# A change to a kernel

A Trainium2 kernel in raw Bass. Each change is traced through the code before it is run; then its result is given, and at the end why.

## The inputs

From the reference program:

~~~python
D_MODEL = 2048
BATCH = 1
SEQ = 256
DEPTH = 2
EPS = 1e-6
POOL_WINDOWS = (2, 4, 8, 16)
POOL_GROUPS = len(POOL_WINDOWS)
POOL_WIDTH = D_MODEL // 2
POOL_GC = POOL_WIDTH // POOL_GROUPS
DSA_HEADS = 16
DSA_HEAD_DIM = 64
DSA_WIDTH = DSA_HEADS * DSA_HEAD_DIM
IDX_HEADS = 16
IDX_DIM = 64
DSA_MAX_TOPK = 256
Q_BLOCK = 128
SWA_Q_HEADS = 32
SWA_KV_HEADS = 4
SWA_HEAD_DIM = 64
SWA_WIDTH = SWA_Q_HEADS * SWA_HEAD_DIM
WINDOW = 128
NUM_BUCKETS = 32
MAX_DISTANCE = 1024
BIAS_HEADS = 32
EVEN_SPLITS = (POOL_WIDTH, POOL_WIDTH,
               DSA_WIDTH, DSA_HEAD_DIM, DSA_HEAD_DIM,
               DSA_WIDTH,
               IDX_HEADS * IDX_DIM, IDX_DIM, IDX_HEADS)
EVEN_IN = sum(EVEN_SPLITS)
EVEN_OUT_IN = POOL_WIDTH + DSA_WIDTH
ODD_SPLITS = (SWA_WIDTH, SWA_KV_HEADS * SWA_HEAD_DIM, SWA_KV_HEADS * SWA_HEAD_DIM, SWA_WIDTH)
ODD_IN = sum(ODD_SPLITS)
DEPTH_2 = 1
N_HEADS = 8
HEAD_DIM = 128
ATTN_W = N_HEADS * HEAD_DIM
MOBA_BLOCK = 256
MOBA_TOPK = 3
LRU_CONV = 4
def setup_inputs(seed=0):
    out = dict(first_inputs(seed))
    for name, value in second_inputs(seed + 1).items():
        if name != "x":
            out[name + "_2"] = value
    return out
def setup_inputs(seed=0):
    import zlib
    import numpy as np
    out = dict(_drawn_inputs(seed))
    spreads = {}
    factors = {'even_norm': 2.721,
     'even_pool_scale': 5.976,
     'even_q_gain': 8.0,
     'even_k_gain': 8.0,
     'odd_norm': 8.0,
     'odd_q_gain': 8.0,
     'odd_k_gain': 8.0,
     'odd_sinks': 8.775,
     'norm_mix_g_2': 12.13,
     'gate_b_2': 30.915,
     'rel_table_2': 200.0,
     'lru_ba_2': 200.0,
     'lru_bx_2': 200.0,
     'norm_mlp_g_2': 110.139,
     'final_g_2': 21.78,
     'lru_conv_b_2': 64.0,
     'lru_lambda_2': 26.472,
     'w_attn_o_2': 7.786,
     'lru_conv_w_2': 8.0,
     'lru_wa_2': 8.0,
     'lru_wx_2': 8.0,
     'w_lru_o_2': 8.0}
    for name, (base, spread) in spreads.items():
        noise = np.random.default_rng([zlib.crc32(name.encode()), seed]).standard_normal(out[name].shape)
        drawn = base * np.exp(spread * noise) if base else spread * noise
        out[name] = jnp.asarray(drawn.astype(out[name].dtype))
    for name, factor in factors.items():
        out[name] = (out[name] * factor).astype(out[name].dtype)
    return out
~~~

## The kernel

This version passes the check below. Parts that the changes do not touch are left out, as marked.

~~~python
import math
from contextlib import ExitStack, contextmanager
import numpy as np
import concourse.bass as bass
from concourse import mybir
F32 = mybir.dt.float32
F32R = mybir.dt.float32r
ALU = mybir.AluOpType
ACT = mybir.ActivationFunctionType
AX_X = mybir.AxisListType.X
P = 128
T = 256
D = 2048
NT = D // P
HALF = NT // 2
# ... lines 16 to 18 left out
SUB = 1024
AHEAD = 4
BLK = 4 * P
DSA_HEADS, SWA_HEADS, MOBA_HEADS = 16, 32, 8
HD = 64
# ... lines 24 to 27 left out
ROWS = 384
LN1P_TERMS = 11
POOL_WINDOWS = (2, 4, 8, 16)
# ... lines 31 to 38 stand in the diff
L2_SILU = (25, 41, 56, 65)
L2_ORDER = ("q0", "q1", "g0", "q2", "g1", "q3", "g2", "g3")
L2_SUMS = (10, 20, 34, 52)
L2_VAR = (11, 21, 35, 52)
L2_ROOT = (11, 21, 35, 53)
L2_START = (13, 27, 41, 55)
L3_CONV, L3_GATES, L3_LRU, L3_SC = 28, 48, 59, 48
# ... lines 46 to 57 stand in the diff
class Count:
    def __init__(self, sem):
        self.sem, self.base, self.i, self.step = sem, 0, None, 0
    @property
    def value(self):
        return self.base if self.i is None else self.i * self.step + self.base
    def add(self, n=1):
        self.base += n
        return self.value
@contextmanager
def loop(eng, n, steps):
    starts = [c.base for c, _ in steps]
    with eng.Fori(0, n) as i:
        for c, step in steps:
            c.i, c.step = i, step
        yield i
    for (c, step), start in zip(steps, starts):
        assert c.base == start + step, (c.sem, c.base - start, step)
        c.base, c.i = start + n * step, None
class Attention:
# ... lines 78 to 85 left out
        blocks = [(h, kt) for h in range(4) for kt in range(self.units[u][1] + 1)]
# ... lines 87 to 98 left out
    def high_at(self, u):
        last = u == len(self.units) - 1
# ... lines 101 to 109 left out
BEFORE = {}
_u = _b = _p = _f = 0
for _a in (DSA, SWA, MOBA):
# ... lines 113 to 119 stand in the diff
    def fixed(name, shape, dt=F32):
        t = nc.alloc_sbuf_tensor_at(name, shape, dt, offset=place[0])
        place[0] += -(-4 * int(np.prod(shape[1:])) // 32) * 32
        assert place[0] <= nc.sbuf_usable_end, (name, place[0])
        return t
    def view(name, shape, offset, dt=F32):
        return nc.alloc_sbuf_tensor_at(name, shape, dt, offset=offset)
    with ExitStack() as ctx:
        def sem(name):
            return ctx.enter_context(nc.semaphore(name))
        X = fixed("X", [P, NT, T])
        RAW = fixed("RAW", [P, AHEAD, SUB])
        WH = fixed("WH", [P, AHEAD, SUB], F32R)
        WL = fixed("WL", [P, AHEAD, SUB], F32R)
        h_at = place[0]
        H2 = fixed("H2", [P, NT, 2, T], F32R)
        HH, HL = H2[:, :, 0, :], H2[:, :, 1, :]
        g_at = place[0]
        G2 = fixed("G2", [P, NT, 2, T], F32R)
        GH, GL = G2[:, :, 0, :], G2[:, :, 1, :]
        s_at = place[0]
        S = fixed("S", [P, 8 * HALF, T])
        small = fixed("small", [P, N_SMALL])
        ident = fixed("ident", [P, P])
# ... lines 144 to 149 stand in the diff
        pts = fixed("pts", [P, 2, 512])
        TF = fixed("TF", [P, 512])
        o_sb = fixed("o_sb", [P, 512])
# ... lines 153 to 163 left out
        def gunit(k):
            return g_at + 4 * UNIT * k
# ... lines 166 to 168 left out
        TABS = view("TABS", [33, 96], unit(7) + 4 * 3 * ROWS)
        SQTMP = view("SQTMP", [P, 2, T], pts_at)
        ONEHOT = view("ONEHOT", [33, 3, ROWS], unit(6))
# ... lines 172 to 183 left out
        K2 = view("K2", [P, 4, T], unit(4))
        V2 = view("V2", [P, 2, 2, P], unit(4) + 16 * T)
        KV2 = view("KV2", [P, 4, T], unit(5))
# ... lines 187 to 193 stand in the diff
        XC2 = view("XC2", [P, HALF, 2, T], gunit(2), F32R)
        XCH, XCL = XC2[:, :, 0, :], XC2[:, :, 1, :]
        LRU_I = view("LRU_I", [P, HALF, T], gunit(2))
        LRU_A = view("LRU_A", [P, HALF, T], gunit(3))
        LRU_A2 = view("LRU_A2", [P, HALF, T], pts_at)
# ... lines 199 to 208 stand in the diff
        GAIN = view("GAIN", [P, D], s_at + 4 * 48 * T)
        Y = view("Y", [P, 2, D], s_at + 4 * 16 * T)
        SQ_OUT = view("SQ_OUT", [P, 2 * ROUNDS, WIDE], h_at)
# ... lines 212 to 217 left out
        GP = ctx.enter_context(nc.psum_tensor("GP", [P, 2, 4, T], F32))
        LOG = ctx.enter_context(nc.psum_tensor("LOG", [P, 2, 512], F32))
        PT = ctx.enter_context(nc.psum_tensor("PT", [P, 4, P], F32))
        OP = ctx.enter_context(nc.psum_tensor("OP", [P, 512], F32))
# ... lines 222 to 228 left out
        hi_ready, lo_ready, subs_used = sem("hi_ready"), sem("lo_ready"), sem("subs_used")
        highs_used = sem("highs_used")
        psum_free, lo_taken = sem("psum_free"), sem("lo_taken")
        consts_in = sem("consts_in")
        gain_in, small_in, sq0_ready = sem("gain_in"), sem("small_in"), sem("sq0_ready")
        x_in_sem = [sem(f"x_in{k}") for k in range(4)]
        hh_ready, hl_ready = sem("hh_ready"), sem("hl_ready")
        gh_ready, gl_ready = sem("gh_ready"), sem("gl_ready")
        sq_ready, ssq_done = sem("sq_ready"), sem("ssq_done")
        var_ready, std_ready = sem("var_ready"), sem("std_ready")
        gate_ready = sem("gate_ready")
        dve_step, pool_step, act_step = sem("dve_step"), sem("pool_step"), sem("act_step")
        consts_set = sem("consts_set")
        rows_done, rows_copied, rows_stored = sem("rows_done"), sem("rows_copied"), sem("rows_stored")
        bias_in = [sem("bias_in0"), sem("bias_in1")]
        idx_ready, idx_free, relu_used = sem("idx_ready"), sem("idx_free"), sem("relu_used")
        score_ready, score_causal = sem("score_ready"), sem("score_causal")
        log_ready, log_free = sem("log_ready"), sem("log_free")
        max_ready, p_ready = sem("max_ready"), sem("p_ready")
        pt_ready, pt_taken, pv_done = sem("pt_ready"), sem("pt_taken"), sem("pv_done")
        o_ready, ot_ready, ot_taken, gated = sem("o_ready"), sem("ot_ready"), sem("ot_taken"), sem("gated")
# ... lines 250 to 264 stand in the diff
        block = ctx.enter_context(nc.Block())
        @block.sync
        def _(sp):
            for k in range(AHEAD):
                sp.dma_start(X[:, 4 * k:4 * k + 4, :], x_in[:, 4 * k:4 * k + 4, :]).then_inc(x_in_sem[k], 16)
                sp.dma_start(RAW[:, k, :], w_in[k]).then_inc(raw_full[k], 16)
            with sp.Fori(1, n_subs // AHEAD) as i:
                for k in range(AHEAD):
                    sp.wait_ge(lo_ready, AHEAD * i + (k + 1 - AHEAD))
                    sp.dma_start(RAW[:, k, :], w_in[AHEAD * i + k]).then_inc(raw_full[k], 16)
# ... lines 275 to 279 left out
            sp.wait_ge(out_done, 16 * 2 * ROUNDS)
        @block.tensor
        def _(pe):
            sub, blk = Count(subs_used), Count(psum_free)
# ... lines 284 to 293 left out
            def take_sub():
                pe.wait_ge(lo_ready, sub.value + 1)
                return sub.base % AHEAD
# ... lines 297 to 301 left out
            def gemm(R2, nkt=NT, k0=0, ready=None, tiles=None, tick=None):
                ps = halves_of(open_block())
                for group in [(j,) for j in range(nkt // 4)] if tick or ready or tiles is not None else [range(nkt // 4)]:
                    for i, j in enumerate(group):
                        if ready is not None:
                            done, before, step = ready
                            pe.wait_ge(done, before + step * (j + 1))
                        pe.wait_ge(hi_ready, sub.value + i + 1)
                        wh = WH[:, (sub.base + i) % AHEAD].rearrange("p (k n) -> p k n", k=4)
                        for k in range(4):
                            if tiles is not None:
                                pe.wait_ge(hl_ready, tiles + 4 * j + k + 1)
                            for n in range(2):
                                mm = pe.matmul(ps[:, n], wh[:, k, n * P:(n + 1) * P], R2[:, k0 + 4 * j + k],
                                               start=(j == 0 and k == 0), stop=False, skip_group_check=True)
                        mm.then_inc(highs_used, 1)
                    for j in group:
                        wl = WL[:, take_sub()].rearrange("p (k n) -> p k n", k=4)
                        for k in range(4):
                            for n in range(2):
                                mm = pe.matmul(ps[:, n, 1, :], wl[:, k, n * P:(n + 1) * P],
                                               R2[:, k0 + 4 * j + k, 0, :], start=False,
                                               stop=(4 * j + k == nkt - 1), skip_group_check=True)
                        mm.then_inc(subs_used, 1)
# ... lines 326 to 357 stand in the diff
                    if pairs[0] == 0:
                        halves.append(GP[:, open_block() % 2])
                    for j in pairs:
                        if b == 0 and j % 2 == 0:
                            pe.wait_ge(gl_ready, waits[j // 2])
                        slot = take_sub()
                        wh = WH[:, slot].rearrange("p (k n) -> p k n", k=2)
                        wl = WL[:, slot].rearrange("p (k n) -> p k n", k=2)
                        for k in range(2):
                            kt = tiles[2 * j + k]
                            for m in range(4):
                                c = slice(m * P, (m + 1) * P)
                                high, mm = three(halves[b][:, m], wh[:, k, c], wl[:, k, c], R2[:, kt],
                                                 start=(j == 0 and k == 0 and m % 2 == 0), stop=(j == 7 and k == 1))
                        high.then_inc(highs_used, 1)
                        mm.then_inc(subs_used, 1)
# ... lines 374 to 380 left out
            def ssq(n):
                pe.wait_ge(sq_ready, n + 1)
                pe.matmul(OP[:, 0:T], ones[:, :], SQACC[:, 0, :], start=True, stop=False)
                pe.matmul(OP[:, 0:T], ones[:, :], SQACC[:, 1, :], start=False, stop=True)\
                  .then_inc(ssq_done, 1)
            def transposes(src, wait, done, free):
                pe.wait_ge(*wait)
                if pt_free[0]:
                    pe.wait_ge(*pt_free[0])
                for b, ap in enumerate(src):
                    mm = pe.transpose(PT[:, b, :], ap, ident[:, :])
                mm.then_inc(done, 1)
                pt_free[0] = free
            def attend(a, tick, q_of, k_of, v_of):
                u0, bank0, pk0, f0 = BEFORE[a]
                L = LBUF[a]
# ... lines 397 to 508 left out
            def tick2(n):
# ... lines 510 to 512 left out
                if n == 4:
                    pe.wait_ge(once["ksq2"], 1)
                    pe.wait_ge(log_free, BEFORE[SWA][1])
                    for a in range(2):
                        r = slice(HD * a, HD * a + HD)
                        mm = pe.matmul(LOG[r, 0, :].rearrange("p (a t) -> p a t", a=2), ones[r, 0:HD],
# ... lines 519 to 525 left out
                if n in L2_SUMS:
# ... lines 527 to 529 left out
                    for qt in range(2):
                        for t in range(4):
                            c = 8 * qt + 2 * t
                            mm = by_halves(PT[:, 0, c:c + 2], SQ2[:, t, qt * P:(qt + 1) * P], pair[:, :],
                                           start=True, stop=True)
                    mm.then_inc(q2_summed, 1)
                    pt_free[0] = (q2_taken, j + 1)
            for b in range(16):
# ... lines 538 to 554 stand in the diff
                if half == 0:
                    pe.wait_ge(once["xc_lo"], 1)
# ... lines 557 to 560 left out
                slot = take_sub()
                for gate in range(2):
                    for n in range(4):
                        c = slice((4 * gate + n) * P, (4 * gate + n + 1) * P)
                        high, mm = three(gate_sums(gate, n), WH[:, slot, c], WL[:, slot, c], XC2[:, 4 * half + n],
                                   start=(n % 2 == 0), stop=True)
                high.then_inc(highs_used, 1)
                mm.then_inc(subs_used, 1)
                sub.add()
            for b in range(20):
# ... lines 571 to 584 stand in the diff
            gemm(H2, tiles=48)
            ssq(3)
            def turn(n):
# ... lines 588 to 590 left out
            for n in range(1, 8):
                gemm(H2)
                turn(n)
# ... lines 594 to 600 stand in the diff
        @block.scalar
# ... lines 602 to 608 stand in the diff
                    slot = sub.base % AHEAD
                    act.wait_ge(raw_full[slot], raw[slot].add(16))
                    if sub.i is not None or sub.base >= AHEAD:
                        act.wait_ge(highs_used, sub.value - (AHEAD - 1))
                    act.activation(WH[:, slot], RAW[:, slot], ACT.Copy).then_inc(hi_ready, 1)
                    sub.add()
                    if tick:
                        tick(j)
            def block_splits(tick=None, subs=4):
                splits(subs, tick)
                leave_low(subs)
            def leave_low(subs):
                act.wait_ge(subs_used, used.add(subs))
                if blk.base:
                    act.wait_ge(psum_free, blk.value)
                blk.add()
                act.activation(LO[:, :, :], halves_of(blk.base - 1)[:, :, 1, :], ACT.Copy).then_inc(lo_taken, 1)
            def wide_splits(n, tick=None):
                splits(n, tick)
                used.add(n)
                blk.add()
# ... lines 630 to 634 left out
            def h_hi(gain, t0, n, ready):
                act.wait_ge(*ready)
                for k in range(n):
                    act.activation(HH[:, bass.ds(t0 + k, 1), :], X[:, bass.ds(t0 + k, 1), :], ACT.Copy,
                                   scale=small[:, bass.ds(t0 + (SMALL[gain] + k), 1)]).then_inc(hh_ready, 1)
            def paired_residual_blocks(gain, tick):
                wide_splits(14, tick)
                first = (psum_free, blk.value)
# ... lines 643 to 651 left out
                used.add(4)
                blk.add()
                h_hi(gain, 8, 2, (psum_free, blk.value))
# ... lines 655 to 665 stand in the diff
                due = [(u, d, flush, a.units[u][0], a.units[u][1], f0 + a.n_flushes(u))
                       for u, d, flush in a.due(tick)]
                for u, d, flush, chunk, qt, fl in due:
                    if d - 5 in range(len(a.packs(u))):
# ... lines 670 to 673 left out
                        act.activation(pts[:, k % 2, :].rearrange("p (b q) -> p b q", b=4), PT[:, :, :],
                                       ACT.Copy).then_inc(pt_taken, 1)
                    if flush == 2:
                        act.wait_ge(ot_ready, fl + 1)
                        if fl:
                            act.wait_ge(gl_ready, FLUSHED[fl - 1])
# ... lines 680 to 780 left out
                if n in L2_ROOT:
                    root(q_var[:, 0, :], q_var[:, 1, :])
# ... lines 783 to 792 stand in the diff
            def lru_sigmoids(gate, half):
                dst, b = ((LRU_M, "ba"), (LRU_I, "bx"))[gate]
                for n in range(4):
                    t = 4 * half + n
                    ins = act.activation(dst[:, t, :], gate_sums(gate, n), ACT.Sigmoid, bias=col(b, t))
# ... lines 798 to 803 left out
            def tick3(n):
# ... lines 805 to 837 left out
                if n == L3_LRU + 6:
                    act.wait_ge(psum_free, L3_BLOCKS - 4)
                    act.activation(S[:, 32:40, :], S[:, 32:40, :], ACT.Gelu_apprx_tanh)\
                       .then_inc(once["gelu_ready"], 1)
                if n == L3_LRU + 17:
                    act.wait_ge(once["lru_ready"], 1)
                    act.activation(GH[:, 8:16, :], S[:, 32:40, :], ACT.Copy).then_inc(gh_ready, 1)
# ... lines 845 to 847 left out
            for b in range(20):
                block_splits(lambda j: tick3(4 * b + j))
                if 4 * b + 4 in (L3_GATES, L3_GATES + 8):
                    splits(1)
# ... lines 852 to 874 stand in the diff
                act.activation(GH[:, bass.ds(t0, 2), :], UT, ACT.Square)
                act.activation(UU, UT, ACT.Square).then_inc(gh_ready, 1)
            def take_turned(n):
                q, h = n // 2, n % 2
                act.wait_ge(xt_ready, n + 1)
                act.activation(XT[:, h, WIDE * q:WIDE * q + WIDE].rearrange("p (b t) -> p b t", b=4), PT[:, :, :],
                               ACT.Copy).then_inc(xt_taken, 1)
# ... lines 882 to 915 left out
        def _(dve):
# ... lines 917 to 921 left out
            def splits(n, tick=None):
                for j in range(n):
                    slot = sub.base % AHEAD
                    dve.wait_ge(hi_ready, sub.value + 1)
                    if sub.i is not None or sub.base >= AHEAD:
                        dve.wait_ge(subs_used, sub.value - (AHEAD - 1))
                    dve.tensor_tensor(WL[:, slot], RAW[:, slot], WH[:, slot].bitcast(F32), ALU.subtract)\
                       .then_inc(lo_ready, 1)
                    sub.add()
                    if tick:
                        tick(j)
            def step(ins):
                ins.then_inc(dve_step, 1)
                dve.wait_ge(dve_step, steps_n.add())
            def block_done(n):
                dve.wait_ge(subs_used, used.add(n))
                blk.add()
                return GP[:, (blk.base - 1) % 2]
            def whole(dst, n=4):
                used.add(n)
                dve.wait_ge(lo_taken, lo.add())
                blk.add()
                return dve.tensor_tensor(dst, halves_of(blk.base - 1)[:, :, 0, :], LO[:, :, :], ALU.add)
            def rs_of(n):
                return rs[:, None, :].to_broadcast([P, n, T])
            def times_rs(dst):
                step(whole(dst))
                dve.tensor_tensor(dst, dst, rs_of(2), ALU.mult).then_inc(psum_free, 1)
# ... lines 950 to 962 left out
            def token_norm(n):
                rsqrt(OP[:, 0:T], D, TF[:, 0:T], TF[:, T:], rs[:, :], (ssq_done, n + 1))
            def h_lo(gain, t0, n):
                for k in range(n):
                    s = bass.ds(t0 + k, 1)
                    dve.wait_ge(hh_ready, hh.add())
                    dve.scalar_tensor_tensor(out=HL[:, s, :], in0=X[:, s, :],
                                             scalar=small[:, bass.ds(t0 + (SMALL[gain] + k), 1)],
                                             in1=HH[:, s, :].bitcast(F32), op0=ALU.mult, op1=ALU.subtract)\
                       .then_inc(hl_ready, 1)
            def g_lo(dst, src, hi):
                dve.wait_ge(gh_ready, gh.add())
                dve.tensor_tensor(dst, src, hi.bitcast(F32), ALU.subtract).then_inc(gl_ready, 1)
# ... lines 976 to 981 left out
            def add_residual(t0):
                block_done(4)
                ps, s = halves_of(blk.base - 1), bass.ds(t0, 2)
                step(dve.tensor_tensor(X[:, s, :], ps[:, :, 0, :], X[:, s, :], ALU.add))
                dve.tensor_tensor(X[:, s, :], ps[:, :, 1, :], X[:, s, :], ALU.add).then_inc(psum_free, 1)
# ... lines 987 to 1000 left out
            def paired_residual_blocks(gain, tick):
# ... lines 1002 to 1012 left out
                h_lo(gain, 8, 2)
                for t0 in (10, 12, 14):
                    splits(3)
# ... lines 1016 to 1028 stand in the diff
                tf = TF[:, :].rearrange("p (b q) -> p b q", b=4)
                due = [(u, d, flush, a.units[u][0], a.units[u][1], f0 + a.n_flushes(u))
                       for u, d, flush in a.due(tick)]
# ... lines 1032 to 1187 left out
            def tick2(n):
# ... lines 1189 to 1204 left out
                if n in L2_VAR:
                    j = L2_VAR.index(n)
                    variance(PT[:, 0, 0:16], HD, q_var[:, 0, :], (q2_summed, j + 1))
                    dve.wait_ge(var_ready, std.base + 1)
# ... lines 1209 to 1216 left out
            for b in range(16):
                splits(4, lambda j: tick2(4 * b + j))
                name = L2_ORDER[b // 2]
# ... lines 1220 to 1230 stand in the diff
                    times_rs(S[:, bass.ds(8 * i + 2 * b, 2), :])
            def taps(dst, src, t, name, n, bias=None):
                w = col(name, HALF * (n - 1) + t)
                if bias is None:
                    ins = dve.tensor_scalar(dst, src, w, None, ALU.mult)
                else:
                    ins = dve.tensor_scalar(dst, src, w, col(bias, t), ALU.mult, ALU.add)
                for d in range(1, n):
                    step(ins)
                    ins = dve.scalar_tensor_tensor(out=dst[:, d:], in0=src[:, 0:T - d],
# ... lines 1241 to 1256 left out
            def softplus():
# ... lines 1258 to 1269 left out
                step(dve.scalar_tensor_tensor(out=acc, in0=acc, scalar=2.0, in1=y, op0=ALU.mult, op1=ALU.add))
                dve.tensor_scalar(SP8[:, 6, :], acc, -8.0, None, ALU.mult)
# ... lines 1272 to 1281 stand in the diff
                    ins = taps(XC[:, k // 2, :], S[:, 24 + k // 2, :], k // 2, "conv_w", 4, "conv_b")
                    if k == 14:
                        ins.then_inc(once["xc_ready"], 1)
# ... lines 1285 to 1314 left out
                if k == 16:
                    dve.wait_ge(once["gelu_ready"], 1)
                    dve.tensor_tensor(S[:, 32:40, :], S[:, 32:40, :], S[:, 24:32, :], ALU.mult)\
                       .then_inc(once["lru_ready"], 1)
                if k == 18:
                    g_lo(GL[:, 8:16, :], S[:, 32:40, :], GH[:, 8:16, :])
            for b, t0 in enumerate(8 * u + 2 * k for u in (3, 5, 6, 4, 2) for k in range(4)):
                splits(4, lambda j: tick3(4 * b + j))
                times_rs(S[:, t0:t0 + 2, :])
                if 4 * b + 4 in (L3_GATES, L3_GATES + 8):
                    splits(1)
                    used.add(1)
# ... lines 1327 to 1353 stand in the diff
                dve.scalar_tensor_tensor(out=UT, in0=UT, scalar=0.0, in1=rs_of(2), op0=ALU.max, op1=ALU.mult)\
                   .then_inc(psum_free, 1)
# ... lines 1356 to 1400 left out
        def _(pool):
            steps_n = Count(pool_step)
            def step(ins):
                ins.then_inc(pool_step, 1)
                pool.wait_ge(pool_step, steps_n.add())
# ... lines 1406 to 1460 left out
            load_biases(SWA, (0, 1))
            squares(1, lambda j: (psum_free, L1_BLOCKS - (5, 4, 2, 0)[j]))
# ... lines 1463 to 1468 stand in the diff
def buckets(max_distance):
    n = np.arange(T)
# ... lines 1471 to 1473 left out
def shape_constants():
# ... lines 1475 to 1483 left out
    const = np.zeros((P, P + 64), np.float32)
# ... lines 1485 to 1488 left out
def blocks(w, cols, wide=256, tiles=range(NT)):
    w = w[:, cols]
    k, n = w.shape
    w = w.reshape(k // P, P, n)[list(tiles)[:k // P]]
    per = SUB // wide
    w = w.reshape(k // (per * P), per, P, n // wide, wide).transpose(3, 0, 2, 1, 4)
    return w.reshape(-1, P, SUB)
# ... lines 1496 to 1498 left out
def weight_stream(a):
# ... lines 1500 to 1503 left out
    subs = [keys.reshape(4, 4, P, 256).transpose(0, 2, 1, 3).reshape(4, P, SUB)]
# ... lines 1505 to 1509 left out
    w = f["odd_w_in"]
    subs += [blocks(w, r(2048, 512))]
# ... lines 1512 to 1525 stand in the diff
    for g in range(4):
        subs += [up[g], blocks(f["w_mlp_down_2"][D * g:D * g + D], r(0, D), WIDE)]
    return np.concatenate(subs, axis=0)
def tiles(v):
    return np.asarray(v, np.float32).reshape(-1, P).T
def kernel(**a):
    import concourse.bacc as bacc
    from concourse.bass_utils import run_bass_kernel_spmd
    onehot, const = shape_constants()
    twice = lambda v: np.tile(np.asarray(v, np.float32).reshape(HD, 1), (2, 1))
    small = np.concatenate(
# ... lines 1537 to 1543 stand in the diff
    rel, rel2 = np.asarray(a["rel_bias"], np.float32), np.asarray(a["rel_table_2"], np.float32)
    tables = np.zeros((33, 96), np.float32)
    tables[0:32, 0:16], tables[0:32, 32:64], tables[0:32, 64:72] = rel[:, 0:16], rel, rel2
# ... lines 1547 to 1553 stand in the diff
    out = nc.dram_tensor("y_dram", [P, 2, D], F32, kind="ExternalOutput").ap()
    build(nc, *ins, out)
# ... lines 1556 to 1558 left out
~~~

## The check

Each version is built for the chip and then run in the instruction-level simulator with its race detector on. The run must end, and the outputs must be finite and agree with the reference within bounds. A version can fail by a data race, a semaphore race, a deadlock, NaN or inf, wrong values, a read of memory that it has not written, or a refusal by the build. The simulator fills memory that was never written with NaN and refuses most reads of bytes that still belong to an earlier tile.

## Change 1, to the kernel above

~~~diff
--- before.py
+++ after.py
@@ -31,8 +31,8 @@
 L1_PROJ = 1 + 20
 L1_BLOCKS = L1_PROJ + 2 + 2 + 4
 L2_BLOCKS = L1_BLOCKS + 18 + 2 + 4
-L3_BLOCKS = L2_BLOCKS + 32
-MIX_BLOCKS = L3_BLOCKS + 48
+L3_BLOCKS = L2_BLOCKS + 30
+MIX_BLOCKS = L3_BLOCKS + 24
 OUT_BLOCKS = MIX_BLOCKS + 8
 L1_INDEX, L1_QUERIES, L1_ATTEND, L1_POOL = 16, 32, 48, 80
 L1_SILU = (58, 65)
@@ -46,12 +46,13 @@
 L1_OUT_TILES = (8, 9, 10, 11, 0, 1, 2, 3, 4, 5, 6, 7, 12, 13, 14, 15)
 WIDE = 512
 ROUNDS = D // WIDE
+LAST_SUBS = 1
 WARM = 24
 SMALL = {}
 N_SMALL = 0
 for _name, _n in (("g_even", NT), ("g_odd", NT), ("g_mix", NT), ("g_mlp", NT),
                   ("pool_scale", HALF), ("dsa_q", 1), ("dsa_k", 1), ("swa_q", 1), ("swa_k", 1),
-                  ("gate_b", 3 * NT), ("conv_w", 4 * HALF), ("conv_b", HALF), ("ba", HALF),
+                  ("conv_w", 4 * HALF), ("conv_b", HALF), ("ba", HALF),
                   ("bx", HALF), ("lam", HALF), ("sc_w", 3 * HALF), ("sinks", SWA_HEADS)):
     SMALL[_name] = N_SMALL
     N_SMALL += _n
@@ -113,7 +114,7 @@
     BEFORE[_a] = (_u, _b, _p, _f)
     _n = len(_a.units)
     _u, _b, _p, _f = _u + _n, _b + _a.n_banks(_n), _p + _a.n_packs(_n), _f + _a.n_flushes(_n)
-def build(nc, x_in, w_in, small_in_dram, tables_in, onehot_in, const_in, final_in, out):
+def build(nc, x_in, w_in, small_in_dram, tables_in, onehot_in, const_in, final_in, gate_in, out):
     n_subs = w_in.shape[0]
     bias_rows = nc.dram_tensor("bias_rows", [DSA_HEADS + SWA_HEADS + MOBA_HEADS, ROWS], F32, kind="Internal")
     place = [-(-nc.sbuf_base // 64) * 64]
@@ -144,6 +145,7 @@
         ones = fixed("ones", [P, P])
         pair = fixed("pair", [P, 2])
         rs = fixed("rs", [P, T])
+        rs_tok = fixed("rs_tok", [P, 2])
         SQACC = fixed("SQACC", [P, 2, T])
         LO = fixed("LO", [P, 2, T])
         pts_at = place[0]
@@ -187,7 +189,6 @@
         KSQ2 = view("KSQ2", [P, 2, T], unit(5) + 16 * T)
         RK2 = view("RK2", [P, 2, T], unit(5) + 24 * T)
         SQ2 = view("SQ2", [P, 4, T], unit(7))
-        V3T = view("V3T", [P, HALF, T], gunit(0))
         V3 = view("V3", [P, 2, HALF, P], gunit(3))
         SC2 = view("SC2", [P, HALF, 2, T], unit(5), F32R)
         SCH, SCL = SC2[:, :, 0, :], SC2[:, :, 1, :]
@@ -199,10 +200,10 @@
         LRU_M = S[:, 24:32, :]
         XC = S[:, 56:64, :]
         SP8 = view("SP8", [P, 8, HALF], rq_at)
-        MIX = S[:, 0:16, :]
-        SG = S[:, 16:18, :]
-        MT = S[:, 20:22, :]
-        YT = S[:, 22:24, :]
+        MIX = view("MIX", [P, 2, D], s_at)
+        SG = view("SG", [P, 2, WIDE], s_at + 4 * 16 * T)
+        YT = view("YT", [P, 2, WIDE], s_at + 4 * 20 * T)
+        GATE_B = [view(f"GATE_B{k}", [P, D], s_at + 4 * t * T) for k, t in enumerate((24, 56, 48))]
         UT = S[:, 0:2, :]
         UU = S[:, 4:6, :]
         XT = view("XT", [P, 2, D], s_at + 4 * 32 * T)
@@ -250,15 +251,14 @@
         out_ready, out_done, last_squares = [sem("out_ready0"), sem("out_ready1")], sem("out_done"), sem("last_squares")
         xt_ready, xt_taken, gain_last, last_rs = sem("xt_ready"), sem("xt_taken"), sem("gain_last"), sem("last_rs")
         half_done, half_added = sem("half_done"), sem("half_added")
-        mix_ready = sem("mix_ready")
+        mix_ready, mix_turned = sem("mix_ready"), sem("mix_turned")
+        gate_b_in = [sem(f"gate_b_in{k}") for k in range(3)]
         q2_squared, q2_summed, q2_taken = sem("q2_squared"), sem("q2_summed"), sem("q2_taken")
         silu1, silu2, kv_head_ready = sem("silu1"), sem("silu2"), sem("kv_head_ready")
         once = {n: sem(n) for n in (
             "va_transposed", "va_taken", "ksq1", "ksq1_summed", "q1_squared", "q1_summed",
             "dsa_operands", "silu_pool", "pooled", "pooled_hi", "pooled_lo",
             "v2_transposed", "v2_taken", "ksq2", "ksq2_summed",
-            "v3_transposed0", "v3_transposed1", "v3_transposed2", "v3_transposed3",
-            "v3_taken0", "v3_taken1", "v3_taken2", "v3_taken3",
             "sc_ready0", "sc_hi0", "sc_lo0", "sc_ready1", "sc_hi1", "sc_lo1", "xc_ready", "xc_hi", "xc_lo", "abs_lam", "exp_lam",
             "sp_ready", "lru_taken", "decays", "a_squared", "m2_ready", "mult_ready", "gelu_ready",
             "lru_ready")}
@@ -326,32 +326,49 @@
                         sub.add()
                         if tick:
                             tick(j)
-            def by_token(first=None, last=False):
+            def by_token(R2=G2, n=8, k0=0, first=None, tiles=None, after={}, last=False):
                 ps = GP[:, open_block() % 2].rearrange("p (h n) t -> p h (n t)", h=2)
-                def held(g, h, w, j, k, start=False, stop=False):
-                    return pe.matmul(ps[:, h], g[:, 2 * j + k, h * P:(h + 1) * P], w[:, k],
+                def held(part, h, w, j, k, start=False, stop=False):
+                    return pe.matmul(ps[:, h], R2[:, k0 + 2 * j + k, part, h * P:(h + 1) * P], w[:, k],
                                      start=start, stop=stop, skip_group_check=True)
-                for j in range(8):
+                def highs(slot, j, h, k):
+                    w = WH[:, slot].rearrange("p (k n) -> p k n", k=2)
+                    held(0, h, w, j, k, start=(j == 0 and k == 0))
+                    return held(1, h, w, j, k)
+                def lows(slot, j, h):
+                    w = WL[:, slot].rearrange("p (k n) -> p k n", k=2)
+                    for k in range(2):
+                        mm = held(0, h, w, j, k, stop=(j == n - 1 and k == 1))
+                    return mm
+                for j in range(n - LAST_SUBS if last else n):
                     if first is not None:
                         pe.wait_ge(gl_ready, first + j)
                     pe.wait_ge(hi_ready, sub.value + 1)
-                    wh = WH[:, sub.base % AHEAD].rearrange("p (k n) -> p k n", k=2)
-                    wl = WL[:, sub.base % AHEAD].rearrange("p (k n) -> p k n", k=2)
-                    for turn in ((0,), (1,)) if last and j == 7 else ((0, 1),):
-                        for k in range(2):
-                            for h in turn:
-                                held(GH, h, wh, j, k, start=(j == 0 and k == 0))
-                                mm = held(GL, h, wh, j, k)
-                        if turn[-1]:
-                            mm.then_inc(highs_used, 1)
-                        take_sub()
-                        for h in turn:
-                            for k in range(2):
-                                mm = held(GH, h, wl, j, k, stop=(j == 7 and k == 1))
-                        if not turn[-1]:
-                            mm.then_inc(half_done, 1)
+                    for k in range(2):
+                        if tiles is not None:
+                            pe.wait_ge(hl_ready, tiles + 2 * j + k + 1)
+                        for h in range(2):
+                            mm = highs(sub.base % AHEAD, j, h, k)
+                    mm.then_inc(highs_used, 1)
+                    take_sub()
+                    for h in range(2):
+                        mm = lows(sub.base % AHEAD, j, h)
                     mm.then_inc(subs_used, 1)
                     sub.add()
+                    if j in after:
+                        after[j]()
+                if last:
+                    for h in range(2):
+                        for i in range(LAST_SUBS):
+                            j, slot = n - LAST_SUBS + i, (sub.base + i) % AHEAD
+                            pe.wait_ge(lo_ready, sub.value + i + 1)
+                            for k in range(2):
+                                highs(slot, j, h, k)
+                            mm = lows(slot, j, h)
+                            if h:
+                                mm.then_inc(subs_used, 1)
+                        if h == 0:
+                            mm.then_inc(half_done, 1)
             def gemm_pair(R2, tiles, waits, tick):
                 halves, n = [], 0
                 for b, pairs in ((0, range(6)), (1, range(6)), (0, (6, 7)), (1, (6, 7))):
@@ -538,17 +555,12 @@
                 gemm(H2, tick=lambda j: tick2(4 * b + j))
             gemm_pair(G2, range(NT), (8, 10, 12, 14), lambda n: tick2(64 + n))
             gemms(1, G2)
-            gemm(H2, tiles=32)
-            ssq(2)
-            for b in range(3):
-                gemm(H2)
+            by_token(H2, tiles=32, after={3: lambda: ssq(2)})
+            by_token(H2)
             gemms(2, H2)
             def tick3(n):
-                if n < 4:
-                    transposes([V3T[:, 4 * (n // 2) + t, (n % 2) * P:(n % 2 + 1) * P] for t in range(4)],
-                               (psum_free, L2_BLOCKS + 4), once[f"v3_transposed{n}"], (once[f"v3_taken{n}"], 1))
                 if n == MOBA.at[0]:
-                    pe.wait_ge(psum_free, L2_BLOCKS + 12)
+                    pe.wait_ge(psum_free, L2_BLOCKS + 10)
                 attend(MOBA, n, lambda h, qt: S[:, h, qt * P:(qt + 1) * P],
                        lambda h, nk: S[:, HALF + h, 0:nk], lambda h, kt: V3[:, kt, h, :])
             def lru_gates(half):
@@ -571,14 +583,19 @@
                 gemm(H2, tick=lambda j: tick3(4 * b + j))
                 if 4 * b + 4 in (L3_GATES, L3_GATES + 8):
                     lru_gates((4 * b + 4 - L3_GATES) // 8)
-            for B2, k0, ready in ((G2, 0, (gl_ready, 18)), (G2, HALF, (gl_ready, 19)),
-                                  (SC2, 0, (once["sc_lo1"], 1))):
-                pe.wait_ge(*ready)
-                with loop(pe, 4, [(sub, 3 * AHEAD), (blk, 4)]):
-                    for _ in range(2):
-                        gemm(H2)
-                        gemm(B2, nkt=HALF, k0=k0)
-            gemm(G2, ready=(gl_ready, 19, 2))
+            for B2, k0, ready in ((G2, 0, (gl_ready, 18)), (G2, HALF, (gl_ready, 19))):
+                with loop(pe, 4, [(sub, 3 * AHEAD), (blk, 2)]):
+                    by_token(H2)
+                    pe.wait_ge(*ready)
+                    by_token(B2, 4, k0)
+            def turn_mix(q, h):
+                transposes([MIX[:, h, WIDE * q + b * P:WIDE * q + (b + 1) * P] for b in range(4)],
+                           (mix_ready, q + 1), mix_turned, (gl_ready, 20 + 2 * q + h))
+            for q in range(ROUNDS):
+                by_token(H2, after={3 + 2 * h: lambda h=h: turn_mix(q - 1, h) for h in range(2)} if q else {})
+                pe.wait_ge(once["sc_lo1"], 1)
+                by_token(SC2, 4)
+            gemm(G2, ready=(gl_ready, 19, 2), tick=lambda j: turn_mix(3, j) if j < 2 else None)
             for b in range(3):
                 gemm(G2)
             gemms(1, G2)
@@ -594,7 +611,7 @@
             for g in range(4):
                 if g:
                     gemms(2, H2)
-                by_token(28 + 8 * g)
+                by_token(first=28 + 8 * g)
                 by_token()
                 by_token()
                 by_token(last=(g == 3))
@@ -602,7 +619,7 @@
         def _(act):
             sub, blk = Count(hi_ready), Count(psum_free)
             raw = [Count(raw_full[k]) for k in range(AHEAD)]
-            gr, var, mix, used = Count(gate_ready), Count(var_ready), Count(mix_ready), Count(subs_used)
+            var, used = Count(var_ready), Count(subs_used)
             rounds = [(sub, 16), (blk, 4), (used, 16)] + [(c, 16 * 4) for c in raw]
             def splits(n, tick=None):
                 for j in range(n):
@@ -655,11 +672,13 @@
                 for t0 in (10, 12, 14):
                     wide_splits(4)
                     h_hi(gain, t0, 2, (psum_free, blk.value))
+            def mix_hi(q, h):
+                act.wait_ge(mix_turned, 2 * q + h + 1)
+                act.activation(GH[:, 4 * q:4 * q + 4, h * P:(h + 1) * P], PT[:, :, :], ACT.Copy).then_inc(gh_ready, 1)
             def residual_blocks(gain):
-                with loop(act, 2, rounds) as i:
-                    for b in range(4):
-                        wide_splits(4)
-                        h_hi(gain, 8 * i + 2 * b, 2, (psum_free, blk.value))
+                for b in range(8):
+                    wide_splits(4, lambda j: mix_hi(3, j) if b == 0 and j < 2 else None)
+                    h_hi(gain, 2 * b, 2, (psum_free, blk.value))
             def attend(a, tick):
                 u0, _, pk0, f0 = BEFORE[a]
                 L = LBUF[a]
@@ -783,10 +802,11 @@
             for b in range(16):
                 block_splits(lambda j: tick2(4 * b + j))
             paired_residual_blocks("g_mix", lambda j: tick2(64 + j))
-            block_splits()
+            splits(4)
             token_root()
-            for b in range(3):
-                block_splits()
+            wide_splits(4)
+            used.add(4)
+            wide_splits(8)
             with loop(act, 2, rounds):
                 for _ in range(4):
                     block_splits()
@@ -852,23 +872,18 @@
                     used.add(1)
                     lru_subs.append(sub.base - AHEAD)
             sc_hi(1)
-            for branch in range(3):
-                last = branch == 2
-                steps = [(sub, 12), (blk, 4), (used, 12)] + [(c, 16 * 3) for c in raw] + [(mix, 2)] * last
-                with loop(act, 4, steps) as i:
-                    for b in range(2):
-                        block_splits()
-                        act.wait_ge(psum_free, blk.value)
-                        for k in range(2):
-                            t = 4 * i + (2 * b + k + SMALL["gate_b"] + NT * branch)
-                            ins = act.activation(SG[:, k, :], MT[:, k, :], ACT.Sigmoid,
-                                                 bias=small[:, bass.ds(t, 1)])
-                        ins.then_inc(gate_ready, 1)
-                        block_splits(subs=2)
-                        if last:
-                            t = bass.ds(4 * i + 2 * b, 2)
-                            act.wait_ge(mix_ready, mix.add())
-                            act.activation(GH[:, t, :], MIX[:, t, :], ACT.Copy).then_inc(gh_ready, 1)
+            def gates():
+                act.wait_ge(psum_free, blk.value)
+                act.activation(SG[:, :, :], SG[:, :, :], ACT.Sigmoid).then_inc(gate_ready, 1)
+            for branch in range(2):
+                with loop(act, 4, [(sub, 12), (blk, 2), (used, 12)] + [(c, 16 * 3) for c in raw]):
+                    wide_splits(8)
+                    gates()
+                    wide_splits(4)
+            for q in range(ROUNDS):
+                wide_splits(8, lambda j: mix_hi(q - 1, j // 2 - 1) if q and j in (3, 5) else None)
+                gates()
+                wide_splits(4)
             residual_blocks("g_mlp")
             def hidden_hi(t0):
                 act.wait_ge(psum_free, blk.value)
@@ -1016,13 +1031,15 @@
                     add_residual(t0)
                     splits(1)
                     h_lo(gain, t0, 2)
+            def mix_lo(q, h):
+                c = slice(h * P, (h + 1) * P)
+                g_lo(GL[:, 4 * q:4 * q + 4, c], PT[:, :, :], GH[:, 4 * q:4 * q + 4, c])
             def residual_blocks(gain):
-                with loop(dve, 2, adds + [(hh, 8)]) as i:
-                    for b in range(4):
-                        splits(3)
-                        add_residual(8 * i + 2 * b)
-                        splits(1)
-                        h_lo(gain, 8 * i + 2 * b, 2)
+                for b in range(8):
+                    splits(3, lambda j: mix_lo(3, j) if b == 0 and j < 2 else None)
+                    add_residual(2 * b)
+                    splits(1)
+                    h_lo(gain, 2 * b, 2)
             def attend(a, tick, scale, gate=None, mask=None):
                 u0, bank0, pk0, f0 = BEFORE[a]
                 L, B = LBUF[a], BBUF[a]
@@ -1220,11 +1237,21 @@
                 t0 = 4 * int(name[1]) + (NT if name[0] == "g" else 0) + 2 * (b % 2)
                 times_rs(S[:, t0:t0 + 2, :])
             paired_residual_blocks("g_mix", lambda j: tick2(64 + j))
-            for b in range(4):
-                splits(4)
-                if b == 0:
-                    token_norm(2)
-                times_rs(V3T[:, 2 * b:2 * b + 2, :])
+            splits(4)
+            token_norm(2)
+            diag = TF[:, 0:T].rearrange("p (h t) -> p h t", h=2)
+            step(dve.tensor_tensor(diag, rs[:, :].rearrange("p (h t) -> p h t", h=2),
+                                   ident[:, None, :].to_broadcast([P, 2, P]), ALU.mult))
+            step(dve.tensor_reduce(rs_tok[:, :], diag, AX_X, ALU.add))
+            splits(4)
+            for q in range(2):
+                if q:
+                    splits(8)
+                ps = block_done(8).rearrange("p (h n) t -> p h (n t)", h=2)
+                for h in range(2):
+                    ins = dve.tensor_scalar(V3[:, h, 4 * q:4 * q + 4, :].rearrange("p a d -> p (a d)"), ps[:, h],
+                                            rs_tok[:, h:h + 1], None, ALU.mult)
+                ins.then_inc(psum_free, 1)
             with loop(dve, 2, rounds) as i:
                 for b in range(4):
                     splits(4)
@@ -1272,10 +1299,6 @@
                 dve.tensor_scalar(SP8[:, 7, :], acc, 8.0, None, ALU.mult).then_inc(once["sp_ready"], 1)
             lam = col("lam", 0, HALF)
             def tick3(n):
-                if n < 4:
-                    dve.wait_ge(once[f"v3_transposed{n}"], 1)
-                    dve.tensor_copy(V3[:, n % 2, 4 * (n // 2):4 * (n // 2) + 4, :], PT[:, :, :])\
-                       .then_inc(once[f"v3_taken{n}"], 1)
                 attend(MOBA, n, lambda h, qt: MHD ** -0.5)
                 k = n - L3_CONV
                 if k in range(0, 16, 2):
@@ -1327,27 +1350,32 @@
             sc_product(1)
             sc_lo(1)
             dve.wait_ge(once["sc_lo1"], 1)
-            for branch in range(3):
-                last = branch == 2
-                steps = [(sub, 12), (used, 12), (blk, 4), (lo, 4), (steps_n, 2 if branch == 0 else 4), (gr, 2)]
-                steps += [(gh, 2)] * last
-                with loop(dve, 4, steps) as i:
-                    for b in range(2):
-                        mix = MIX[:, bass.ds(4 * i + 2 * b, 2), :]
-                        splits(4)
-                        times_rs(MT)
-                        splits(2)
-                        whole(YT, 2).then_inc(psum_free, 1)
-                        dve.wait_ge(psum_free, blk.value)
-                        dve.wait_ge(gate_ready, gr.add())
-                        if branch == 0:
-                            dve.tensor_tensor(mix, YT, SG, ALU.mult)
-                            continue
-                        step(dve.tensor_tensor(YT, YT, SG, ALU.mult))
-                        ins = dve.tensor_tensor(mix, mix, YT, ALU.add)
-                        if last:
-                            ins.then_inc(mix_ready, 1)
-                            g_lo(GL[:, bass.ds(4 * i + 2 * b, 2), :], mix, GH[:, bass.ds(4 * i + 2 * b, 2), :])
+            def mix_block(branch, q, tick=None):
+                c = bass.ds(WIDE * q, WIDE)
+                splits(8, tick)
+                ps = block_done(8).rearrange("p (h n) t -> p h (n t)", h=2)
+                for h in range(2):
+                    ins = dve.scalar_tensor_tensor(out=SG[:, h, :], in0=ps[:, h], scalar=rs_tok[:, h:h + 1],
+                                                   in1=GATE_B[branch][:, c], op0=ALU.mult, op1=ALU.add)
+                ins.then_inc(psum_free, 1)
+                splits(4)
+                ps = block_done(4).rearrange("p (h n) t -> p h (n t)", h=2)
+                dve.wait_ge(gate_ready, gr.add())
+                y = YT if branch else MIX[:, :, c]
+                for h in range(2):
+                    ins = dve.tensor_tensor(y[:, h], ps[:, h], SG[:, h, :], ALU.mult)
+                ins.then_inc(psum_free, 1)
+                if branch:
+                    dve.wait_ge(psum_free, blk.value)
+                    return dve.tensor_tensor(MIX[:, :, c], MIX[:, :, c], YT[:, :, :], ALU.add)
+            for branch in range(2):
+                dve.wait_ge(gate_b_in[branch], 16)
+                with loop(dve, 4, [(sub, 12), (used, 12), (blk, 2), (gr, 1)]) as i:
+                    mix_block(branch, i)
+            dve.wait_ge(gate_b_in[2], 16)
+            for q in range(ROUNDS):
+                mix_block(2, q, lambda j: mix_lo(q - 1, j // 2 - 1) if q and j in (3, 5) else None)\
+                    .then_inc(mix_ready, 1)
             residual_blocks("g_mlp")
             def hidden(t0):
                 step(whole(UT))
@@ -1463,6 +1491,9 @@
             load_biases(SWA, range(2, 8))
             squares(2, lambda j: (psum_free, L2_BLOCKS - (5, 4, 2, 0)[j]))
             load_biases(MOBA, (0, 1))
+            for k, done in enumerate(("lru_ready", "lru_ready", "sc_ready1")):
+                pool.wait_ge(once[done], 1)
+                pool.dma_start(GATE_B[k][:, :], gate_in[k:k + 1, :].to_broadcast([P, D])).then_inc(gate_b_in[k], 16)
             squares(3, lambda j: (psum_free, MIX_BLOCKS + 2 + 2 * j))
             pool.wait_ge(psum_free, OUT_BLOCKS)
             pool.dma_start(GAIN[:, :], final_in.to_broadcast([P, D])).then_inc(gain_last, 16)
@@ -1512,14 +1543,14 @@
     subs += [blocks(w, r((2560 if b[0] == "g" else 0) + BLK * int(b[1]), BLK)) for b in L2_ORDER]
     subs += [paired(blocks(f["odd_w_out"], r(0, 2 * BLK), BLK)), blocks(f["odd_w_out"], r(2 * BLK, 2 * BLK))]
     w = f["w_in_2"]
-    subs += [blocks(w, r(2048, 1024)), blocks(w, r(0, 2048))]
+    subs += [blocks(w, r(2048, 1024), WIDE), blocks(w, r(0, 2048))]
     xr, gr, sb, sc, sx = (blocks(w, r(3072 + 1024 * k, 1024)) for k in range(5))
     ga, gx = (f[n].reshape(2, 4, P, P).transpose(0, 2, 1, 3).reshape(2, P, 512) for n in ("lru_wa_2", "lru_wx_2"))
     gates = np.concatenate([ga, gx], axis=2)
     subs += [xr, sc, sx, gates[:1], gr[:8], gates[1:], gr[8:], sb]
     for k, n in enumerate(("w_attn_o_2", "w_lru_o_2", "w_sc_o_2")):
-        gates = blocks(w, r(8192 + D * k, D)).reshape(8, 4, P, SUB)
-        outs = blocks(f[n], r(0, D)).reshape(8, 2, P, SUB)
+        gates = blocks(w, r(8192 + D * k, D), WIDE).reshape(4, 8, P, SUB)
+        outs = blocks(f[n], r(0, D), WIDE).reshape(4, 4, P, SUB)
         subs += [np.concatenate([gates, outs], axis=1).reshape(-1, P, SUB)]
     subs += [blocks(f["w_out_2"], r(0, D))]
     up = blocks(f["w_mlp_up_2"], r(0, 4 * D)).reshape(4, 32, P, SUB)
@@ -1537,7 +1568,7 @@
         [tiles(a[n][0]) for n in ("even_norm", "odd_norm", "norm_mix_g_2", "norm_mlp_g_2")]
         + [tiles(a["even_pool_scale"][0])]
         + [twice(a[n][0]) for n in ("even_q_gain", "even_k_gain", "odd_q_gain", "odd_k_gain")]
-        + [tiles(a["gate_b_2"][0])] + [tiles(v) for v in a["lru_conv_w_2"][0]]
+        + [tiles(v) for v in a["lru_conv_w_2"][0]]
         + [tiles(a[n][0]) for n in ("lru_conv_b_2", "lru_ba_2", "lru_bx_2", "lru_lambda_2")]
         + [tiles(v) for v in a["sc_conv_w_2"][0]]
         + [np.broadcast_to(np.asarray(a["odd_sinks"][0], np.float32), (P, SWA_HEADS))], axis=1)
@@ -1547,7 +1578,8 @@
     tables[32] = 1.0
     x = np.asarray(a["x"], np.float32)[0].T.reshape(NT, P, T).transpose(1, 0, 2)
     arrays = {"x": x, "w": weight_stream(a), "small": small, "tables": tables, "onehot": onehot,
-              "const": const, "final": np.asarray(a["final_g_2"]).reshape(1, D)}
+              "const": const, "final": np.asarray(a["final_g_2"]).reshape(1, D),
+              "gates": np.asarray(a["gate_b_2"][0]).reshape(3, D)}
     arrays = {n + "_dram": np.ascontiguousarray(v, dtype=np.float32) for n, v in arrays.items()}
     nc = bacc.Bacc("TRN2", target_bir_lowering=False, num_devices=1)
     ins = [nc.dram_tensor(n, v.shape, F32, kind="ExternalInput").ap() for n, v in arrays.items()]
~~~

### Trace

1. Hunks in order.
 - Constants: `L3_BLOCKS = L2_BLOCKS + 30`, `MIX_BLOCKS = L3_BLOCKS + 24`; `LAST_SUBS = 1`; `gate_b` leaves `small`.
 - `build` gains `gate_in`. `rs_tok` [P,2] is new and V3T goes.
 - MIX, SG and YT become token-major views; MT goes; GATE_B gets three [P,2048] views at tiles 24, 56 and 48 of S.
 - Semaphores: `mix_turned` and `gate_b_in[3]` are added, the v3 ones go.
 - PE: `by_token` is generalised; V, gates and branch outputs go through it; `turn_mix` transposes MIX through PT.
 - ACT: `mix_hi`, `gates`, unrolled `residual_blocks`. DVE: `mix_lo`, `rs_tok`, V3 written directly, `mix_block`.
 - Pool: three gate-bias DMAs. Host: WIDE weight blocks and the `gates` array.

2. Do the block constants agree? V was 4 blocks and is 2; `gemms(2, H2)` covers 2048 columns, 8 blocks of 256; layer 3 has 20. 2+8+20 = 30. The mix has 3 branches x 4 rounds x 2 blocks = 24. MOBA's wait becomes L2_BLOCKS + 2 + 8, matching `+ 10`.

3. V projection. PE runs subs 0..3, then `ssq(2)`, then 4..7. DVE runs `splits(4)`, then `token_norm(2)`, which needs ssq_done 3. PE needs only lo of subs 0..3 before `ssq(2)`, so no cycle. ACT: `splits(4)`, `token_root()`, `wide_splits(4)`, `used.add(4)`, `wide_splits(8)`: 16 subs, used 16, blk 2. DVE: 4+4+8 splits, two `block_done(8)`, two psum_free. The wait `tiles + 2 * j + k + 1` runs 33..48, one per H2 tile.

4. `rs_tok`. `rs` holds the same token row on every partition because `ones` sums over them; multiplied by `ident` and reduced, partition p of column h gets rs[h*128+p]. TF is free once the steps of `token_norm` complete, and each new op is wrapped in `step`. V3 [P, h, head, 128] gets ps[:, h] of 512 columns = heads 4q..4q+3. The scalar is [P,1] SBUF with one PSUM input, which is legal.

5. `by_token(last=True)`: subs 0..6 take the ordinary path; sub 7 runs h=0 with half_done, then h=1 with subs_used. The missing `highs_used` would matter only to an ACT split four subs later, and none follows. The wait on lo_ready covers hi, since DVE waited hi_ready first.

6. Branch loops. PE has 8+4 subs and 2 blocks; ACT steps are (sub, 12), (blk, 2), (used, 12), raw 48 = 3 per slot x 16; DVE has (blk, 2), (gr, 1), used 8+4. `gates()` waits psum_free for the gate block, which DVE's second SG write increments; DVE then waits gate_ready before multiplying. SG is rewritten in the next round by DVE after its own multiply, and the wait `dve.wait_ge(psum_free, blk.value)` covers that multiply. In branch 0 no such wait follows, but the next round's SG write sits behind `block_done(8)`, and ACT's `gates()` waits for a later count.

7. Transposing MIX. Round q=1: PE sub 3, then `turn_mix(0, 0)`, mix_ready 1, set by DVE before its round-1 splits. ACT's tick at j=3 gives `mix_hi(0, 0)` (3//2-1 = 0), at j=5 gives h=1; DVE is the same; PE's `after` keys are 3 and 5. gl_ready goes 19 to 20, then 21; PT is released by `20 + 2 * q + h`. Last: q=3 is turned after subs 0 and 1 of the next gemm, which there waits 21 and 23; sub 2 waits 25, sub 3 waits 27, and both halves of q=3 give 26 and 27. No cycle, and `by_token(first=28)` still fits. ACT's read of PT precedes DVE's through gh_ready, so the bank is not shared at one time.

8. GATE_B addresses against live data. A tile of S is 4*T = 1024 bytes; each GATE_B is 4*2048 = 8192 bytes, 8 tiles. They take tiles 24..31, 56..63 and 48..55. Tiles 24..31 are LRU_M and 56..63 are XC; `lru_ready` comes from the multiply reading S[24:32], so the first two lie behind their last printed readers. What else occupies 48..55?

9. `SC2 = view("SC2", [P, HALF, 2, T], unit(5), F32R)` is 8*2*256*4 = 16384 bytes, sixteen tiles. The body of `unit` is left out; its sibling is `g_at + 4 * UNIT * k`, and LRU_I at `gunit(2)` followed by LRU_A at `gunit(3)`, 8192 bytes each within the 32768-byte G2, fits UNIT = 2048. With the same form on `s_at`, unit(5) is s_at + 40960, tile 40, so SC2 spans 40960..57344. GATE_B[2] spans 49152..57344: exactly SC2's tiles k = 4..7, both high and low parts.

10. Could `unit` place SC2 elsewhere? SC2 must survive until branch 2, while G2 holds the two other branch operands and H2 the norm. Tiles 0..23 hold MIX, SG and YT. Of tiles 24..63, only 32..47 would avoid all three GATE_B views, and 32..39 hold the gelu product until `g_lo(GL[:, 8:16, :], S[:, 32:40, :], ...)`. The stream writes units 5 and 6 as the short convolution's operands, so SC2 over units 5 and 6 fits the linear reading.

11. Is the DMA ordered against SC2's users? Pool waits `once["sc_ready1"]`, the product's signal, then issues the DMA into 48..55. ACT's `sc_hi(1)` stands behind that product and writes the high part of half 1; DVE's `sc_lo(1)` writes the low part. Their waits are left out, but sc_hi1 and sc_lo1 follow ready1 by name and by `dve.wait_ge(once["sc_lo1"], 1)`. Pool waits for neither, so DMA write and ACT/DVE writes on the same bytes have no order. Later PE reads SC2 in `by_token(SC2, 4)` after its wait for sc_lo1, while the DMA's gate_b_in[2] is awaited by DVE. Even in a lucky order, either the matmul operands or the bias rows are overwritten.

12. Remaining: the host order of 8 gate subs then 4 output subs per 512 columns matches PE; `small` and SMALL both drop gate_b; the `gates` array is last before `out`, matching the signature. SBUF growth is a few bytes of `rs_tok`, offset by 192 bytes fewer in `small`.

13. Weighing: counts and handshakes close. The overlap of GATE_B[2] with the upper half of SC2 does not; it depends on the unseen `unit`, which the layout pins strongly. The race detector should report the DMA write against the SC2 accesses before the wrong outputs are compared. Forecast: a data race.

Verdict before the run: it fails with a data race (chance of passing: 8 in 100).

### Result

The version failed with a data race.

~~~text
RaceCondition: Single-core race (core 0)
WRITE(SC2_97) without proper synchronization with prior op WRITE(GATE_B2_108) that updates gate_b_in2 to 16, but this WRITE only waited on gate_b_in2 >= 0. The prior op is SDMA packets on SWDGE queue 0 (qPoolDynamic) engines 0,1,2,3,4,5,6,7,8,9,10,11,12,13,14,15 (#19 on engine 0).
Prior Instruction I-20982 :  PL DMACopy wait:S[sc_ready1]>=1 out=[dt.float32@GATE_B2_108_set:[[2048, 128], [1, 2048]]] in=[dt.float32@gates_dram_set+4096:[[0, 128], [1, 2048]]] queue=qPoolDynamic mode=Copy oob_is_err=True cce_op=AluOpType.bypass single_packet=False ant_dge_precooked=False  update:S[gate_b_in2]+=16
Current Instruction I-14839 : ACT Activation wait:S[sc_ready1]>=1 out=[dt.float32r@SC2_97_set+2048:[[4096, 128], [512, 4], [1, 256]]] in=[dt.float32@S_55_set+5120:[[16384, 128], [1, 1024]], 0, 1, 0] func=ActivationFunctionType.Copy  update:S[sc_hi1]++1
~~~

## Trying a fix

Steps 9 to 11 found this fault: the prior write GATE_B2_108 is Pool's DMA into tiles 48..55, and ACT's SC2_97 write starts 2048 elements into SC2, at tile 48. Both wait only for sc_ready1. Both data sets must survive together, so the bias needs other tiles.

~~~diff
--- before.py
+++ after.py
@@ -204,5 +204,5 @@
         SG = view("SG", [P, 2, WIDE], s_at + 4 * 16 * T)
         YT = view("YT", [P, 2, WIDE], s_at + 4 * 20 * T)
-        GATE_B = [view(f"GATE_B{k}", [P, D], s_at + 4 * t * T) for k, t in enumerate((24, 56, 48))]
+        GATE_B = [view(f"GATE_B{k}", [P, D], s_at + 4 * t * T) for k, t in enumerate((24, 56, 32))]
         UT = S[:, 0:2, :]
         UU = S[:, 4:6, :]
~~~

Tiles 32..39 lie below SC2 and between the other bias views. Their gelu product is last read by ACT's GH copy and DVE's `g_lo`, both ahead of `sc_product(1)` and thus of sc_ready1. XT takes them only much later. No count or space total changes. The risks are a left-out user of these tiles, such as the short convolution, and a fault hidden by the first in the new mix handshakes; both look less likely than a pass. Chance of passing: 80 in 100.

The patched version passed the check.

The run confirms that the move to tiles 32..39 removes the conflict; the patched version was not run on a chip. It cures the fault: the bytes are no longer shared, and no wait was added or given up. The forecast's order rests on left-out lines, the body of `sc_product` and the start of `k == 18`. Pool could instead wait for `gl_ready` 19, which names the last printed reader of those tiles directly.

## Why change 1 failed

The rule is from the Trainium skill's architecture page: engines run in parallel and are ordered only by semaphores. A DMA into bytes that other engines have used needs a wait that covers those uses, and the bytes must stay free of other writes until the last reader of the new data.

Before the change the gate biases lay in `small`, in columns of their own. The load of `GAIN` does write tiles 48..55 by DMA, in both versions, but only after Pool's wait for `OUT_BLOCKS`, when the third branch is over.

A later wait alone would not help easily. `SC2` is read in every round of the third branch, and the same rounds read `GATE_B[2]`.

A chip would be harmed: whichever write lands last destroys the other's live data (not run).

The trace in hindsight. The forecast was right, for the right cause. Steps 9 and 11 decided it, and they hold, as do the `gl_ready` counts 20 to 27 in step 7. Steps 9 and 10 inferred the left-out body of `unit`; the message settles that the two views share bytes, and its `+2048` elements, against a view of 4096, put the shared bytes in the upper half of `SC2`; the exact base, tile 40, stays inferred. Step 11 took the waits of `sc_hi` and `sc_lo` from their names; the printed wait `sc_ready1>=1` on the ACT copy confirms the first. Step 10 named tiles 32..47 as the room outside all three bias views and the gelu product as the tenant of 32..39; the patched version puts the third view there. Step 8's remark on tiles 56 to 63 rested on printed readers only; the patched version keeps that placement and wait.

To carry over. When a change places a new DMA destination over old scratch space, compute the byte span of every view over that space. See that the DMA's wait covers every earlier read and write of the bytes, and choose bytes that no later step writes while the new data is still needed.
